# A change to a kernel

A Trainium2 kernel in Tile. Each change is traced through the code before it is run; then its result is given, and at the end why.

## The inputs

From the reference program:

~~~python
D_MODEL = 2048
BATCH = 1
SEQ = 256
DEPTH = 1
CHUNK = 64
PLE_DIM = 256
D_CONV = D_MODEL
CONV_WIDTH = 3
RET_HEADS = 8
RET_DK = D_MODEL // RET_HEADS
RET_DV = 2 * RET_DK
RET_QK = RET_HEADS * RET_DK
RET_V = RET_HEADS * RET_DV
D_FF = -(-8 * D_MODEL // (3 * 256)) * 256
ROPE_BASE = 10000.0
EPS = 1e-6
SPLITS = (D_CONV, D_CONV, D_CONV, RET_QK, RET_QK, RET_V, RET_V, D_MODEL, D_MODEL)
N_IN = sum(SPLITS)
kernel_name = "hybrid_shortconv_retention_block"
_first_inputs = setup_inputs
_narrow_inputs = setup_inputs
_drawn_inputs = setup_inputs
def setup_inputs(seed: int = 0) -> dict:
    key = jax.random.key(seed)
    ks = jax.random.split(key, 18)
    f32 = jnp.float32
    def w(k, shape, fan_in):
        return jax.random.normal(k, shape, f32) * (fan_in ** -0.5)
    def gain(k, shape):
        return 1.0 + 0.01 * jax.random.normal(k, shape, f32)
    return {
        "x": jax.random.normal(ks[0], (BATCH, SEQ, D_MODEL), f32),
        "p": jax.random.normal(ks[1], (DEPTH, BATCH, SEQ, PLE_DIM), f32),
        "g_mix": gain(ks[2], (DEPTH, D_MODEL)),
        "w_in": w(ks[3], (DEPTH, D_MODEL, N_IN), D_MODEL),
        "conv_w": w(ks[4], (DEPTH, CONV_WIDTH, D_CONV), CONV_WIDTH),
        "w_conv_out": w(ks[5], (DEPTH, D_CONV, D_MODEL), D_CONV),
        "g_ret": gain(ks[6], (DEPTH, RET_V)),
        "w_ret_out": w(ks[7], (DEPTH, RET_V, D_MODEL), RET_V),
        "w_o": w(ks[8], (DEPTH, D_MODEL, D_MODEL), D_MODEL),
        "g_ffn": gain(ks[9], (DEPTH, D_MODEL)),
        "w_ffn_in": w(ks[10], (DEPTH, D_MODEL, 2 * D_FF), D_MODEL),
        "w_ffn_out": w(ks[11], (DEPTH, D_FF, D_MODEL), D_FF),
        "g_ple": gain(ks[12], (DEPTH, D_MODEL)),
        "w_ple_gate": w(ks[13], (DEPTH, D_MODEL, D_MODEL), D_MODEL),
        "w_ple_proj": w(ks[14], (DEPTH, PLE_DIM, D_MODEL), PLE_DIM),
        "g_final": gain(ks[15], (D_MODEL,)),
    }
def setup_inputs(seed=0):
    import zlib
    import numpy as np
    out = dict(_first_inputs(seed))
    spreads = {}
    factors = {}
    for name, (base, spread) in spreads.items():
        noise = np.random.default_rng([zlib.crc32(name.encode()), seed]).standard_normal(out[name].shape)
        drawn = base * np.exp(spread * noise) if base else spread * noise
        out[name] = __import__('jax').numpy.asarray(drawn.astype(out[name].dtype))
    for name, factor in factors.items():
        out[name] = (out[name] * factor).astype(out[name].dtype)
    return out
def setup_inputs(seed=0):
    out = dict(_narrow_inputs(seed))
    wider = {'g_mix': 6.05, 'g_ret': 12.0, 'g_ffn': 10.32, 'g_ple': 12.0, 'g_final': 6.19}
    for name, times in wider.items():
        mean = out[name].mean()
        out[name] = (mean + times * (out[name] - mean)).astype(out[name].dtype)
    return out
def setup_inputs(seed=0):
    import zlib
    import numpy as np
    out = dict(_drawn_inputs(seed))
    spreads = {}
    factors = {'g_ple': 3.283}
    for name, (base, spread) in spreads.items():
        noise = np.random.default_rng([zlib.crc32(name.encode()), seed]).standard_normal(out[name].shape)
        drawn = base * np.exp(spread * noise) if base else spread * noise
        out[name] = __import__('jax').numpy.asarray(drawn.astype(out[name].dtype))
    for name, factor in factors.items():
        out[name] = (out[name] * factor).astype(out[name].dtype)
    return out
~~~

## The kernel

This version passes the check below. Parts that the changes do not touch are left out, as marked.

~~~python
from contextlib import ExitStack
from functools import partial
import numpy as np
import concourse.bass as bass
import concourse.tile as tile
from concourse import mybir
from concourse._compat import with_exitstack
from concourse.masks import make_identity
F32 = mybir.dt.float32
F32R = mybir.dt.float32r
AF = mybir.ActivationFunctionType
ALU = mybir.AluOpType
P = 128
D = 2048
S = 256
NT = S // P
PLE = 256
HEADS = 8
DK = 256
DV = 512
CHUNK = 64
D_FF = 5632
EPS = 1e-6
ROPE_BASE = 10000.0
W = 512
KG = 4
NBLK = 30
FAST3 = (False, True, False, True, False, True, False, False)
FAST2 = (False, True, False, True, False, False, False, False)
FAST4 = (False, True, False, True, True, False, True, False)
C_B, C_C, C_V = 0, D, 2 * D
C_Q, C_K = 3 * D, 4 * D
C_RV = 5 * D
C_RG = C_RV + HEADS * DV
C_GC = C_RG + HEADS * DV
C_GR = C_GC + D
G_MIX, G_FFN, G_PLE, G_CONV, G_RET = 0, 16, 32, 48, 96
def shape_constants():
    f32 = np.float32
    half = DK // 2
    inv = np.power(f32(ROPE_BASE), -np.arange(half, dtype=f32) / f32(half)).astype(f32)
    ang = np.arange(S, dtype=f32)[:, None] * inv[None, :]
    rope = np.stack([np.cos(ang), np.sin(ang)], axis=1).astype(f32)
    gamma = 1.0 - 2.0 ** (-5.0 - np.arange(HEADS))
    n, m = np.arange(S)[None, :], np.arange(S)[:, None]
    decay = np.power(gamma[:, None, None], np.abs(n - m)[None].astype(np.float64))
    decay = decay * (m // CHUNK <= n // CHUNK)[None] * DK**-0.5
    masks = np.concatenate([decay[:, :P, :P], decay[:, :P, :]], axis=2).astype(f32)
    return np.ascontiguousarray(rope), np.ascontiguousarray(masks)
# ... lines 50 to 72 left out
):
    nc = tc.nc
    PSUM = bass.MemoryType.PSUM
    const = ctx.enter_context(tc.tile_pool(name="const", bufs=1))
    small = ctx.enter_context(tc.tile_pool(name="small", bufs=2))
    blk_pool = ctx.enter_context(tc.tile_pool(name="blk", bufs=NBLK))
    diff_pool = ctx.enter_context(tc.tile_pool(name="diff", bufs=4))
    raw_pool = ctx.enter_context(tc.tile_pool(name="raw", bufs=3))
    part_pool = ctx.enter_context(tc.tile_pool(name="part", bufs=6))
    ps_pool = ctx.enter_context(tc.tile_pool(name="ps", bufs=8, space=PSUM))
    dram_pool = ctx.enter_context(tc.tile_pool(name="dram", bufs=1, space=bass.MemoryType.DRAM))
    x_v = x[0].rearrange("(t p) n -> p t n", p=P)
    out_v = out[0].rearrange("(t p) n -> p t n", p=P)
    def blk(shape, dtype, name):
        return blk_pool.tile(shape, dtype, tag="blk", name=name)
    def aux(name):
        return ps_pool.tile([P, 2, S], F32, tag="ps", name=name)
    def bank(name):
        return ps_pool.tile([P, W], F32, tag="ps", name=name)
    waiting = []
    def later(groups, fn):
        waiting.append([groups, fn])
    def group_done():
        for item in waiting:
            item[0] -= 1
        while waiting and min(item[0] for item in waiting) <= 0:
            i = next(i for i, item in enumerate(waiting) if item[0] <= 0)
            waiting.pop(i)[1]()
    gains = const.tile([P, P], F32, name="gains")
    gains_in = small.tile([P, P], F32, name="gains_in", bufs=1)
    mix_in = small.tile([G_FFN, P], F32, name="mix_in", bufs=1)
    nc.sync.dma_start(out=mix_in, in_=g_mix[0].rearrange("(c p) -> c p", p=P))
    ident = const.tile([P, P], F32, name="ident")
    make_identity(nc, ident)
    minus_half = const.tile([P, NT], F32, name="minus_half")
    nc.vector.memset(minus_half, -0.5)
    warm = small.tile([P, NT], F32, name="warm", bufs=1)
    nc.scalar.activation(out=warm, in_=minus_half, func=AF.Sigmoid)
    warm_ps = aux("warm_ps")
    for i in range(16):
        nc.tensor.transpose(out=warm_ps[:, 0, :P], in_=ident, identity=ident)
    def transposed(src, j0, name):
        pt = aux(name)
        for t in range(NT):
            for j in range(2):
                nc.tensor.transpose(
                    out=pt[:, j, t * P : (t + 1) * P],
                    in_=src[:, t, (j0 + j) * P : (j0 + j + 1) * P],
                    identity=ident,
                )
        return pt
    def transposed_split(src, name, gain=None, wide=W, forms=None, tiles=None):
        nk = wide // P
        hi = blk([P, nk, S], F32R, f"{name}_hi")
        lo = blk([P, nk, S], F32R, f"{name}_lo")
        for j0 in range(0, nk, 2):
            pt = transposed(src, j0, f"{name}_t{j0}")
            a = form_source(f"{name}_{j0}") if forms is not None and any(forms[1][len(forms[0]) :]) else None
            if gain is None:
                nc.scalar.copy(out=hi[:, j0 : j0 + 2, :], in_=pt)
                nc.vector.tensor_tensor(
                    out=lo[:, j0 : j0 + 2, :], in0=pt, in1=hi[:, j0 : j0 + 2, :].bitcast(F32), op=ALU.subtract
                )
            else:
                for j in range(2):
                    g = gains[:, gain + j0 + j : gain + j0 + j + 1]
                    nc.scalar.activation(out=hi[:, j0 + j, :], in_=pt[:, j, :], func=AF.Copy, scale=g)
                    nc.vector.scalar_tensor_tensor(
                        out=lo[:, j0 + j, :],
                        in0=pt[:, j, :],
                        scalar=g,
                        in1=hi[:, j0 + j, :].bitcast(F32),
                        op0=ALU.mult,
                        op1=ALU.subtract,
                    )
                    if a is not None:
                        nc.scalar.activation(out=a[:, j, :], in_=pt[:, j, :], func=AF.Copy, scale=g)
            if forms is not None:
                further_forms(a, *forms, f"{name}_{j0}")
        turned = [(hi[:, j, :], lo[:, j, :]) for j in range(nk)]
        if tiles is not None:
            tiles.append((hi, lo))
        return turned
    t1, t2 = slice(0, P), slice(P, 2 * P)
    def further_forms(a, forms, fast, name):
        i = len(forms)
        if not any(fast[i:]):
            forms.append(None)
            return
        stt = nc.vector.scalar_tensor_tensor
        tt = nc.vector.tensor_tensor
        n = 4 if fast[i] else 2
        mix = small.tile([P, 4, P], F32, tag="form_m", name=f"{name}_m", bufs=1)[:, :n, :]
        if fast[i]:
            a11, a12, a21, a22 = a[:, 0, t1], a[:, 1, t1], a[:, 0, t2], a[:, 1, t2]
            stt(out=mix[:, 0, :], in0=a21, scalar=-1.0, in1=a22, op0=ALU.mult, op1=ALU.subtract)
            stt(out=mix[:, 1, :], in0=mix[:, 0, :], scalar=-1.0, in1=a11, op0=ALU.mult, op1=ALU.subtract)
            tt(out=mix[:, 2, :], in0=a11, in1=a21, op=ALU.subtract)
            tt(out=mix[:, 3, :], in0=a12, in1=mix[:, 1, :], op=ALU.subtract)
            more = blk([P, 2, 4, P], F32R, f"{name}_s")
        else:
            tt(out=mix, in0=a[:, :, t1], in1=a[:, :, t2], op=ALU.subtract)
            more = diff_pool.tile([P, 2, 2, P], F32R, tag="diff", name=f"{name}_d")
        nc.scalar.copy(out=more[:, 0], in_=mix)
        tt(out=more[:, 1], in0=mix, in1=more[:, 0].bitcast(F32), op=ALU.subtract)
        forms.append([(more[:, 0, k, :], more[:, 1, k, :]) for k in range(n)])
    def form_source(name):
        return small.tile([P, 2, S], F32, tag="form_a", name=f"{name}_a", bufs=1)
    def thrice(ps, stat, mov, first, last):
        (xh, xl), (wh, wl) = stat, mov
        nc.tensor.matmul(out=ps, lhsT=xh, rhs=wh, start=first, stop=False)
        nc.tensor.matmul(out=ps, lhsT=xh, rhs=wl, start=False, stop=False)
        nc.tensor.matmul(out=ps, lhsT=xl, rhs=wh, start=False, stop=last)
    def plain_group(lhs, w, k0, c1, c2, name):
        ps = [[bank(f"{name}_ps{c}{t}") for t in range(NT)] for c in range(2)]
        n = D // P
        for k in range(0, n, 2):
            ws = halves(load_pair(w, k0 + k, c1, c2, f"{name}_{k}"), f"{name}_{k}")
            for j in range(2):
                xh, xl = lhs[k0 + k + j]
                for c in range(2):
                    for t, ts in enumerate((t1, t2)):
                        thrice(ps[c][t], (xh[:, ts], xl[:, ts]), ws[2 * c + j], k == j == 0, k + j == n - 1)
            group_done()
        return ps
    def product_group(lhs, forms, fast, w, c1, c2, name):
        last_fast = max(i for i, f in enumerate(fast) if f)
        left = {p: 0 for p in range(1, 9)}
        for i, f in enumerate(fast):
            for p in (1, 2, 3, 4, 5, 6, 7) if f else (2, 4, 3, 5) if i < last_fast else (2, 4, 3, 8):
                left[p] += 1 if f else 2
        total, banks = dict(left), {}
        def add(p, stat, mov):
            if p not in banks:
                banks[p] = bank(f"{name}_p{p}")
            thrice(banks[p], stat, mov, left[p] == total[p], left[p] == 1)
            left[p] -= 1
        tt = nc.vector.tensor_tensor
        ca = blk([P, NT, W], F32, f"{name}_ca")
        cb = blk([P, NT, W], F32, f"{name}_cb")
        for i, f in enumerate(fast):
            rows = w[2 * i * P : 2 * (i + 1) * P, :].rearrange("(c p) n -> p c n", p=P)
            raw = raw_pool.tile([P, 4, W], F32, tag="raw", name=f"{name}_raw{i}")
            nc.sync.dma_start(out=raw[:, 1:3, :], in_=rows[:, :, c1 : c1 + W])
            nc.sync.dma_start(out=raw[:, 0:4:3, :], in_=rows[:, :, c2 : c2 + W])
            blocks = lhs[2 * i : 2 * i + 2]
            (a11, a21), (a12, a22) = ([(h[:, t], l[:, t]) for t in (t1, t2)] for h, l in blocks)
            if f:
                b11, b21, b22 = halves(raw[:, 1:4, :], f"{name}_b{i}")
                hi, lo = (part_pool.tile([P, 4, W], F32R, tag="part", name=f"{name}_t{i}_{x}") for x in ("hi", "lo"))
                tt(out=raw[:, 1, :], in0=raw[:, 1, :], in1=raw[:, 0, :], op=ALU.subtract)
                tt(out=raw[:, 0, :], in0=raw[:, 3, :], in1=raw[:, 0, :], op=ALU.subtract)
                nc.scalar.copy(out=hi[:, 0:2, :], in_=raw[:, 0:2, :])
                tt(out=raw[:, 3, :], in0=raw[:, 3, :], in1=raw[:, 1, :], op=ALU.add)
                tt(out=raw[:, 2, :], in0=raw[:, 2, :], in1=raw[:, 3, :], op=ALU.subtract)
                nc.scalar.copy(out=hi[:, 2:4, :], in_=raw[:, 2:4, :])
                for js in (slice(0, 2), slice(2, 4)):
                    tt(out=lo[:, js, :], in0=raw[:, js, :], in1=hi[:, js, :].bitcast(F32), op=ALU.subtract)
                t3, tt1, t4, tt2 = ((hi[:, j, :], lo[:, j, :]) for j in range(4))
                s1, s2, s3, s4 = forms[i]
                for p, stat, mov in (
                    (1, a11, b11),
# ... lines 235 to 240 left out
                ):
                    add(p, stat, mov)
            else:
                b12, b11, b21, b22 = halves(raw, f"{name}_b{i}")
                for j, (x1, x2, b1, b2) in enumerate(((a11, a21, b11, b12), (a12, a22, b21, b22))):
                    add(2, x1, b1)
                    add(4, x2, b1)
                    if i < last_fast:
                        add(5, x2, b2)
                        add(3, forms[i][j], b2)
                    else:
                        add(3, x1, b2)
                        add(8, x2, b2)
            if i == last_fast:
                nc.scalar.copy(out=ca[:, 0, :], in_=banks[1])
                tt(out=cb[:, 0, :], in0=banks[6], in1=ca[:, 0, :], op=ALU.add)
                tt(out=ca[:, 1, :], in0=banks[7], in1=cb[:, 0, :], op=ALU.add)
                tt(out=cb[:, 1, :], in0=banks[5], in1=ca[:, 1, :], op=ALU.add)
                tt(out=cb[:, 0, :], in0=banks[5], in1=cb[:, 0, :], op=ALU.add)
            if i < len(fast) - 1:
                group_done()
        for p, c, t in ((2, ca, 0), (4, ca, 1), (3, cb, 0), (8, cb, 1)):
            if p in banks:
                tt(out=c[:, t, :], in0=banks[p], in1=c[:, t, :], op=ALU.add)
        group_done()
        return ca, cb
    def load(pieces, k0, kn, name, step=KG):
        raw = raw_pool.tile([P, KG, W], F32, tag="raw", name=f"{name}_raw")
        for j in range(0, kn, step):
            at, jn = 0, min(step, kn - j)
            for w, c0, cn in pieces:
                nc.sync.dma_start(
                    out=raw[:, j : j + jn, at : at + cn],
                    in_=w[(k0 + j) * P : (k0 + j + jn) * P, c0 : c0 + cn].rearrange("(c p) n -> p c n", p=P),
                )
                at += cn
        return raw
    def load_pair(w, k, c1, c2, name):
        raw = raw_pool.tile([P, 4, W], F32, tag="raw", name=f"{name}_raw")
        rows = w[k * P : (k + 2) * P, :].rearrange("(c p) n -> p c n", p=P)
        nc.sync.dma_start(out=raw[:, 0:2, :], in_=rows[:, :, c1 : c1 + W])
        nc.sync.dma_start(out=raw[:, 2:4, :], in_=rows[:, :, c2 : c2 + W])
        return raw
    last_copy = [None]
    def halves(src, name):
        n = src.shape[1]
        hi, lo = (part_pool.tile([P, 4, W], F32R, tag="part", name=f"{name}_{x}") for x in ("hi", "lo"))
        last_copy[0] = nc.scalar.copy(out=hi[:, :n, :], in_=src)
        nc.vector.tensor_tensor(out=lo[:, :n, :], in0=src, in1=hi[:, :n, :].bitcast(F32), op=ALU.subtract)
        return [(hi[:, j, :], lo[:, j, :]) for j in range(n)]
    def split(raw, kn, name, pool=None):
        if pool is None:
            return halves(raw[:, :kn, :], name)
        parts = []
        for h0 in range(0, kn, 2):
            hi, lo = (pool.tile([P, 2, W], F32R, tag="blk", name=f"{name}_{x}{h0}") for x in ("hi", "lo"))
            last_copy[0] = nc.scalar.copy(out=hi, in_=raw[:, h0 : h0 + 2, :])
            nc.vector.tensor_tensor(out=lo, in0=raw[:, h0 : h0 + 2, :], in1=hi.bitcast(F32), op=ALU.subtract)
            parts += [(hi[:, j, :], lo[:, j, :]) for j in range(2)]
        return parts
    def products(ps, left, right, t, first, last):
        (xh, xl), (wh, wl) = left, right
        ts = slice(t * P, (t + 1) * P)
        nc.tensor.matmul(out=ps, lhsT=xh[:, ts], rhs=wh, start=first, stop=False)
        nc.tensor.matmul(out=ps, lhsT=xh[:, ts], rhs=wl, start=False, stop=False)
        nc.tensor.matmul(out=ps, lhsT=xl[:, ts], rhs=wh, start=False, stop=last)
    def project(lhs, nk, pieces, name, loaded=None, before=None):
        ps = [bank(f"{name}_ps{t}") for t in range(NT)]
        for k0 in range(0, nk, KG):
            if before is not None:
                before(k0)
            kn = min(KG, nk - k0)
            if loaded is None:
                parts = split(load(pieces, k0, kn, name), kn, name)
            else:
                parts = sum((halves(raw, name) for raw in loaded[k0 // KG]), [])
            for j in range(kn):
                for t in range(NT):
                    products(ps[t], lhs[k0 + j], parts[j], t, k0 + j == 0, k0 + j == nk - 1)
            group_done()
        return ps
    def rsqrt(r, var, scale, name, bias=EPS):
        n = r.shape[1]
        v, h, y, e = (
            small.tile([P, NT], F32, tag=f"{name}_{x}", name=f"{name}_{x}")[:, :n] for x in ("v", "h", "y", "e")
# ... lines 326 to 335 left out
    class RowScale:
        def __init__(self, name, chunks=D // W):
            self.name = name
            self.parts = const.tile([P, NT, chunks], F32, name=f"{name}_parts")
            self.r = const.tile([P, NT], F32, name=f"{name}_r")
        def add(self, src, n, tiles=range(NT)):
            for t in tiles:
                junk = small.tile([P, W], F32, tag="junk", name="junk", bufs=1)
                nc.scalar.activation(
                    out=junk[:, : src.shape[2]],
                    in_=src[:, t, :],
                    func=AF.Square,
                    accum_out=self.parts[:, t, n : n + 1],
                )
        def done(self):
            s = small.tile([P, NT], F32, tag="ssum", name="ssum")
            nc.vector.reduce_sum(s, self.parts, axis=mybir.AxisListType.X)
            rsqrt(self.r, s, 1.0 / D, "rms")
            return [self.r[:, t : t + 1] for t in range(NT)]
        def so_far(self, t, n):
            s = small.tile([P, 1], F32, tag="part", name="part")
            nc.vector.reduce_sum(s, self.parts[:, t, :n], axis=mybir.AxisListType.X)
            nc.vector.tensor_scalar(out=s, in0=s, scalar1=1.0 / D, scalar2=EPS, op0=ALU.mult, op1=ALU.add)
            return s
        def done_with(self, t, n, s):
            rsqrt(self.r[:, t : t + 1], self.parts[:, t, n : n + 1], 1.0 / D, "rms", bias=s)
            return self.r[:, t : t + 1]
    hT, hT_tiles = [], []
    rows1 = RowScale("r1")
    x_in, loaded = [], []
    for n in range(D // W):
        t = blk([P, NT, W], F32, f"x_in{n}")
        step = W // 2 if n == 0 else W
        for c in range(n * W, (n + 1) * W, step):
            nc.sync.dma_start(out=t[:, :, c - n * W : c - n * W + step], in_=x_v[:, :, c : c + step])
        x_in.append(t)
        loaded.append([])
        for k in range(n * KG, (n + 1) * KG, 2):
            raw = blk([P, 2, W], F32, f"g0_raw{k}")
            rows = w_in[0][k * P : (k + 2) * P, C_RG : C_RG + W]
            nc.sync.dma_start(out=raw, in_=rows.rearrange("(c p) n -> p c n", p=P))
            loaded[n].append(raw)
    mix_ps = aux("mix_ps")
    nc.tensor.transpose(out=mix_ps[:, 0, :G_FFN], in_=mix_in, identity=ident[:G_FFN, :G_FFN])
    nc.vector.tensor_copy(gains[:, :G_FFN], mix_ps[:, 0, :G_FFN])
    def ready_x(k0):
        n = k0 // KG
        hT.extend(transposed_split(x_in[n], f"hT{n}", G_MIX + 4 * n, tiles=hT_tiles))
    first = project(hT, D // P, [], "g0", loaded=loaded, before=ready_x)
    with tc.issue_after(last_copy[0].ins):
        for n in range(D // W):
            rows1.add(x_in[n], n)
    r1 = rows1.done()
    for row, src in (
        (G_FFN, g_ffn),
        (G_PLE, g_ple),
        (G_CONV, conv_w.rearrange("a t d -> a (t d)")),
        (G_RET, g_ret),
    ):
        n = src.shape[1] // P
        nc.sync.dma_start(out=gains_in[row : row + n, :], in_=src[0].rearrange("(c p) -> c p", p=P))
    nc.vector.memset(gains_in[:G_FFN, :], 0.0)
    rope_sb = const.tile([P, NT, 2, DK // 2], F32, name="rope_sb")
    nc.sync.dma_start(out=rope_sb, in_=rope.rearrange("(t p) a f -> p t a f", p=P))
    def ready_gains():
        gains_ps = aux("gains_ps")
        nc.tensor.transpose(out=gains_ps[:, 0, :P], in_=gains_in, identity=ident)
        nc.vector.tensor_copy(gains[:, G_FFN:], gains_ps[:, 0, G_FFN:P])
    later(3, ready_gains)
    yrT = []
    def scores(h, qkT, mask):
        sc = aux(f"sc{h}")
        for i, m in enumerate((1, 0)):
            ms = slice(m * P, (m + 1) * P)
            for d in range(2):
                (qh, ql), (kh, kl) = qkT[d], qkT[2 + d]
                for n, (kk, qq) in enumerate(((kh, qh), (kh, ql), (kl, qh))):
                    nc.tensor.matmul(
                        out=sc[:, i, :], lhsT=kk[:, ms], rhs=qq, start=d == n == 0, stop=d == 1 and n == 2
                    )
        pr = small.tile([P, 3 * P], F32, tag="pr", name=f"pr{h}", bufs=1)
        ph = small.tile([P, 3 * P], F32R, tag="ph", name=f"ph{h}", bufs=1)
        pl = small.tile([P, 3 * P], F32R, tag="pl", name=f"pl{h}", bufs=1)
        nc.vector.tensor_tensor(
            out=pr, in0=sc.rearrange("p a n -> p (a n)")[:, P:], in1=mask, op=ALU.mult
        )
        nc.scalar.copy(out=ph, in_=pr)
        nc.vector.tensor_tensor(out=pl, in0=pr, in1=ph.bitcast(F32), op=ALU.subtract)
        return ph, pl
    def mix_values(h, ph, pl, vh, vl, on):
        o_ps = []
        stats = small.tile([P, NT, 2], F32, tag="stats", name=f"stats{h}")
        for t, blocks in enumerate((((1, 0),), ((2, 0), (0, 1)))):
# ... lines 429 to 439 left out
            bn = small.tile([P, 6], F32, tag="bn", name="bn")
# ... lines 441 to 443 left out
        rstd = small.tile([P, NT], F32, tag="rstd", name=f"rstd{h}")
        rsqrt(rstd, stats[:, :, 1], 1.0, "gn")
        shift = small.tile([P, NT], F32, tag="shift", name=f"shift{h}")
# ... lines 447 to 453 left out
    def turn_qk(h, qk, qkT):
        qkT.extend(transposed_split(qk, f"qkT{h}"))
    def attend(h, qkT, mask, vh, vl, on, sg):
        ph, pl = scores(h, qkT, mask)
        later(1, partial(mix, h, ph, pl, vh, vl, on, sg))
    def mix(h, ph, pl, vh, vl, on, sg):
        mix_values(h, ph, pl, vh, vl, on)
        if sg is not None:
            gated(h, on, sg)
    def gated(h, on, sg):
        nc.vector.tensor_tensor(out=on, in0=on, in1=sg, op=ALU.mult)
        later(1, partial(turn_y, h, on))
    def turn_y(h, on):
        yrT.extend(transposed_split(on, f"yrT{h}", G_RET + 4 * h))
    def gate(h, ps=None):
        if ps is None:
            ps = project(hT, D // P, [(w_in[0], C_RG + h * DV, DV)], f"g{h}")
        sg = blk([P, NT, W], F32, f"sg{h}")
        for t in range(NT):
            nc.scalar.activation(out=sg[:, t, :], in_=ps[t], func=AF.Sigmoid, scale=r1[t])
            nc.vector.scalar_tensor_tensor(
                out=sg[:, t, :], in0=ps[t], scalar=r1[t], in1=sg[:, t, :], op0=ALU.mult, op1=ALU.mult
            )
        return sg
    hF = []
    def make_hF():
        for n in range(D // W):
            hi, lo = hT_tiles[n]
            for j0 in (0, 2):
                a = form_source(f"hF{n}_{j0}")
                if any(FAST3[len(hF) :]):
                    js = slice(j0, j0 + 2)
                    nc.vector.tensor_tensor(
                        out=a, in0=hi[:, js, :].bitcast(F32), in1=lo[:, js, :].bitcast(F32), op=ALU.add
                    )
                further_forms(a, hF, FAST3, f"hF{n}_{j0}")
    def rope(h, ps):
        qk = blk([P, NT, W], F32, f"qk{h}")
        for t in range(NT):
            ab = blk([P, 2, 4, P], F32, f"ab{h}_{t}")
            for which in range(2):
                nc.vector.scalar_tensor_tensor(
                    out=ab[:, which],
                    in0=ps[t].rearrange("p (g f) -> p g f", f=P),
                    scalar=r1[t],
                    in1=rope_sb[:, t, which, :].unsqueeze(1).broadcast_to([P, 4, P]),
                    op0=ALU.mult,
                    op1=ALU.mult,
                )
            o4 = qk[:, t, :].rearrange("p (g e f) -> p g e f", e=2, f=P)
            a4 = ab[:, 0].rearrange("p (g e) f -> p g e f", e=2)
            b4 = ab[:, 1].rearrange("p (g e) f -> p g e f", e=2)
            nc.vector.tensor_tensor(
                out=o4[:, :, 0, :], in0=a4[:, :, 0, :], in1=b4[:, :, 1, :], op=ALU.subtract
            )
            nc.vector.tensor_tensor(out=o4[:, :, 1, :], in0=a4[:, :, 1, :], in1=b4[:, :, 0, :], op=ALU.add)
        return qk
    def attend_early(h, qkT, mask, probs):
        probs.extend(scores(h, qkT, mask))
    def mix_late(h, probs, vh, vl, on, sg):
        mix(h, *probs, vh, vl, on, sg)
    def head(h):
        mask = small.tile([P, 3 * P], F32, tag="mask", name=f"mask{h}")
        nc.sync.dma_start(out=mask, in_=masks[h])
        ps = project(hT, D // P, [(w_in[0], C_Q + h * DK, DK), (w_in[0], C_K + h * DK, DK)], f"qk{h}")
        qkT, probs = [], []
        later(2, partial(turn_qk, h, rope(h, ps), qkT))
        later(5, partial(attend_early, h, qkT, mask, probs))
        g, v = product_group(hT, hF, FAST2, w_in[0], C_RG + h * DV, C_RV + h * DV, f"gv{h}")
        sig = blk([P, NT, W], F32, f"sig{h}")
        vh = blk([P, NT, W], F32R, f"vh{h}")
        vl = blk([P, NT, W], F32R, f"vl{h}")
        for t in range(NT):
            nc.scalar.activation(out=vh[:, t, :], in_=v[:, t, :], func=AF.Copy, scale=r1[t])
            nc.vector.scalar_tensor_tensor(
                out=vl[:, t, :],
                in0=v[:, t, :],
                scalar=r1[t],
                in1=vh[:, t, :].bitcast(F32),
                op0=ALU.mult,
                op1=ALU.subtract,
            )
        for t in range(NT):
            nc.scalar.activation(out=sig[:, t, :], in_=g[:, t, :], func=AF.Sigmoid, scale=r1[t])
            nc.vector.scalar_tensor_tensor(
                out=g[:, t, :], in0=g[:, t, :], scalar=r1[t], in1=sig[:, t, :], op0=ALU.mult, op1=ALU.mult
            )
        on = blk([P, NT, W], F32, f"on{h}")
        later(1, partial(mix_late, h, probs, vh, vl, on, g))
    def first_head(h, ps):
        mask = small.tile([P, 3 * P], F32, tag="mask", name=f"mask{h}")
        nc.sync.dma_start(out=mask, in_=masks[h])
        sg = gate(h, ps)
        later(2, make_hF)
        ps = project(hT, D // P, [(w_in[0], C_Q + h * DK, DK), (w_in[0], C_K + h * DK, DK)], f"qk{h}")
        qk = rope(h, ps)
        qkT = []
        later(2, partial(turn_qk, h, qk, qkT))
        ps = project(hT, D // P, [(w_in[0], C_RV + h * DV, DV)], f"v{h}")
        vh = blk([P, NT, W], F32R, f"vh{h}")
        vl = blk([P, NT, W], F32R, f"vl{h}")
        for t in range(NT):
            nc.scalar.activation(out=vh[:, t, :], in_=ps[t], func=AF.Copy, scale=r1[t])
            nc.vector.scalar_tensor_tensor(
                out=vl[:, t, :],
                in0=ps[t],
                scalar=r1[t],
                in1=vh[:, t, :].bitcast(F32),
                op0=ALU.mult,
                op1=ALU.subtract,
            )
        on = blk([P, NT, W], F32, f"on{h}")
        later(1, partial(attend, h, qkT, mask, vh, vl, on, sg))
    acc = [dram_pool.tile([P, NT, W], F32, name=f"acc{n}") for n in range(D // W)]
    def ret_out(half):
        n0 = half * D // P
        for n in range(0, D // W, 2):
            ps = plain_group(yrT, w_ret_out[0], n0, n * W, (n + 1) * W, f"ro{half}_{n}")
            for c in (n, n + 1):
                part = blk([P, NT, W], F32, f"acc{half}_{c}")
                if half == 1:
                    nc.sync.dma_start(out=part, in_=acc[c])
                for t in range(NT):
                    if half == 0:
                        nc.scalar.copy(out=part[:, t, :], in_=ps[c - n][t])
                    else:
                        nc.vector.tensor_tensor(out=part[:, t, :], in0=ps[c - n][t], in1=part[:, t, :], op=ALU.add)
                nc.sync.dma_start(out=acc[c], in_=part)
    first_head(0, first)
    for h in range(1, HEADS // 2):
        head(h)
    head(4)
    ret_out(0)
    for h in range(5, HEADS):
        head(h)
    ycT = []
    def conv_u(n, u, uT, y):
        nc.vector.memset(uT[:, :, 0:2], 0.0)
        for j0 in (0, 2):
            pt = transposed(u, j0, f"uT{n}_{j0}")
            nc.scalar.copy(out=uT[:, j0 : j0 + 2, 2:], in_=pt)
        for j in range(4):
            c = G_CONV + 4 * n + j
            nc.scalar.activation(out=y[:, j, :], in_=uT[:, j, 0:S], func=AF.Copy, scale=gains[:, c : c + 1])
            for tap in (1, 2):
                c += 16
                nc.vector.scalar_tensor_tensor(
                    out=y[:, j, :],
                    in0=uT[:, j, tap : tap + S],
                    scalar=gains[:, c : c + 1],
                    in1=y[:, j, :],
                    op0=ALU.mult,
                    op1=ALU.add,
                )
    def conv_gate(n, cb, y):
        yh = blk([P, 4, S], F32R, f"ych{n}")
        yl = blk([P, 4, S], F32R, f"ycl{n}")
        for j0 in (0, 2):
            js = slice(j0, j0 + 2)
            pt = transposed(cb, j0, f"bT{n}_{j0}")
            nc.vector.tensor_tensor(out=y[:, js, :], in0=pt, in1=y[:, js, :], op=ALU.mult)
            nc.scalar.copy(out=yh[:, js, :], in_=y[:, js, :])
            nc.vector.tensor_tensor(
                out=yl[:, js, :], in0=y[:, js, :], in1=yh[:, js, :].bitcast(F32), op=ALU.subtract
            )
        ycT.extend((yh[:, j, :], yl[:, j, :]) for j in range(4))
    ys = {}
    def conv_cv(n):
        c, v = product_group(hT, hF, FAST2, w_in[0], C_C + n * W, C_V + n * W, f"cv{n}")
        for t in range(NT):
            nc.scalar.activation(out=c[:, t, :], in_=c[:, t, :], func=AF.Copy, scale=r1[t])
            nc.vector.scalar_tensor_tensor(
                out=v[:, t, :], in0=v[:, t, :], scalar=r1[t], in1=c[:, t, :], op0=ALU.mult, op1=ALU.mult
            )
        uT = small.tile([P, 4, S + 2], F32, tag="uT", name=f"uT{n}", bufs=1)
        ys[n] = blk([P, 4, S], F32, f"y{n}")
        later(2, partial(conv_u, n, v, uT, ys[n]))
    def conv_b(n):
        bs = product_group(hT, hF, FAST2, w_in[0], C_B + n * W, C_B + (n + 1) * W, f"cb{n}")
        for i, b in enumerate(bs):
            for t in range(NT):
                nc.scalar.activation(out=b[:, t, :], in_=b[:, t, :], func=AF.Copy, scale=r1[t])
            later(2 + i, partial(conv_gate, n + i, b, ys[n + i]))
    ps = plain_group(hT, w_in[0], 0, C_B, C_B + W, "cb0")
    first_b = [blk([P, NT, W], F32, f"cb0_{i}") for i in range(2)]
    for i, b in enumerate(first_b):
        for t in range(NT):
            nc.scalar.activation(out=b[:, t, :], in_=ps[i][t], func=AF.Copy, scale=r1[t])
# ... lines 642 to 649 left out
    def turn_m(n, m):
        mT.extend(transposed_split(m, f"mT{n}"))
    for n in range(D // W):
        gc, gr = product_group(hT, hF, FAST3, w_in[0], C_GC + n * W, C_GR + n * W, f"gate{n}")
        for g in (gc, gr):
            for t in range(NT):
                nc.scalar.activation(out=g[:, t, :], in_=g[:, t, :], func=AF.Sigmoid, scale=r1[t])
        ret = blk([P, NT, W], F32, f"ret{n}")
        nc.sync.dma_start(out=ret, in_=acc[n])
        nc.vector.tensor_tensor(out=gr, in0=gr, in1=ret, op=ALU.mult)
        gates.append((gc, gr))
    for n in range(0, D // W, 2):
        ps = plain_group(ycT, w_conv_out[0], 0, n * W, (n + 1) * W, f"co{n}")
# ... lines 663 to 668 left out
    x1, h2T, h2F = [], [], []
    rows2 = RowScale("r2")
    def turn_x(n, xn, rows, gain, turned, name, forms=None):
        turned.extend(transposed_split(xn, f"{name}{n}", gain + 4 * n, forms=forms))
        rows.add(xn, n)
    for n in range(0, D // W, 2):
        ps = plain_group(mT, w_o[0], 0, n * W, (n + 1) * W, f"wo{n}")
        for i in range(2):
            xn = blk([P, NT, W], F32, f"x1_{n + i}")
            nc.sync.dma_start(out=xn, in_=x_v[:, :, (n + i) * W : (n + i + 1) * W])
            for t in range(NT):
                nc.vector.tensor_tensor(out=xn[:, t, :], in0=ps[i][t], in1=xn[:, t, :], op=ALU.add)
            x1.append(xn)
            later(1 + i, partial(turn_x, n + i, xn, rows2, G_FFN, h2T, "h2T", (h2F, FAST4)))
    aT = {}
    x2, h3T, pT = x1, [], []
    rows3 = RowScale("r3")
    NF = D_FF // W
    scale2 = [None]
    def turn_a(n, a):
        aT[n] = transposed_split(a, f"aT{n}")
    def ffn_in(n):
        a, b = product_group(h2T, h2F, FAST4 if n > 1 else FAST2, w_ffn_in[0], n * W, D_FF + n * W, f"f{n}")
        r2 = scale2[0] = scale2[0] or rows2.done()
        sa = blk([P, NT, W], F32, f"sa{n}")
        for t in range(NT):
            nc.scalar.activation(out=sa[:, t, :], in_=a[:, t, :], func=AF.Sigmoid, scale=r2[t])
            nc.vector.scalar_tensor_tensor(
                out=a[:, t, :], in0=a[:, t, :], scalar=r2[t], in1=sa[:, t, :], op0=ALU.mult, op1=ALU.mult
            )
            nc.vector.scalar_tensor_tensor(
                out=a[:, t, :], in0=b[:, t, :], scalar=r2[t], in1=a[:, t, :], op0=ALU.mult, op1=ALU.mult
            )
        later(2, partial(turn_a, n, a))
    def ffn_out(chunks, c, last=False):
        ps = [bank(f"fo{chunks[0]}_{c}_ps{t}") for t in range(NT)]
        for n in chunks:
            raw = load([(w_ffn_out[0], c * W, W)], n * KG, KG, f"fo{n}_{c}")
            ws = split(raw, KG, f"fo{n}_{c}")
            for j in range(KG):
                for t in range(NT):
                    ends = n == chunks[0] and j == 0, n == chunks[-1] and j == KG - 1
                    products(ps[t], aT[n][j], ws[j], t, *ends)
            group_done()
        for t in range(NT):
            nc.vector.tensor_tensor(out=x1[c][:, t, :], in0=ps[t], in1=x1[c][:, t, :], op=ALU.add)
        if last:
            later(1, partial(turn_x, c, x2[c], rows3, G_PLE, h3T, "h3T"))
    def turn_p(p_in):
        pT.extend(transposed_split(p_in, "pT", wide=PLE))
# ... lines 719 to 730 left out
    rows4 = RowScale("r4", D // W + 1)
    def embed(t, n, pg, pp, y, part):
        nc.scalar.activation(out=y[:, t, :], in_=pg, func=AF.Sigmoid, scale=r3[t])
        nc.vector.tensor_tensor(out=y[:, t, :], in0=pp, in1=y[:, t, :], op=ALU.mult)
        nc.vector.tensor_tensor(out=y[:, t, :], in0=y[:, t, :], in1=part[:, t, :], op=ALU.add)
        rows4.add(y, n, [t])
# ... lines 737 to 752 left out
    parts = []
    for k0 in range(0, D // P, KG):
        raw = load([(w_ple_gate[0], last * W, W)], k0, KG, f"pg{last}_{k0}")
        parts += split(raw, KG, f"pg{last}_{k0}", pool=blk_pool)
    y = blk([P, NT, W], F32, f"x3_{last}")
    halves = [slice(0, W // 2), slice(W // 2, W)]
    for t in range(NT):
        for i, half in enumerate(halves):
# ... lines 761 to 778 left out
_INS = [
# ... lines 780 to 782 left out
def kernel(**inputs):
# ... lines 784 to 789 left out
    for name, value in given:
        a = np.ascontiguousarray(value)
        arrays[f"in_{name}_dram"] = a
        args.append(
            nc.dram_tensor(f"in_{name}_dram", a.shape, mybir.dt.from_np(a.dtype), kind="ExternalInput").ap()
        )
    args.append(nc.dram_tensor("out_0_dram", (1, S, D), F32, kind="ExternalOutput").ap())
# ... lines 797 to 801 left out
~~~

## The check

Each version is built for the chip and then run in the instruction-level simulator with its race detector on. The run must end, and the outputs must be finite and agree with the reference within bounds. A version can fail by a data race, a semaphore race, a deadlock, NaN or inf, wrong values, a read of memory that it has not written, or a refusal by the build. The simulator fills memory that was never written with NaN and refuses most reads of bytes that still belong to an earlier tile. Tile gives a tile its slot at its first write; tiles of one tag take their slots in the order in which the code first writes them, while other ready work may be reordered; a deadlock over slots is found when the kernel is built.

## Change 1, to the kernel above

~~~diff
--- before.py
+++ after.py
@@ -25,9 +25,7 @@
 W = 512
 KG = 4
 NBLK = 30
-FAST3 = (False, True, False, True, False, True, False, False)
-FAST2 = (False, True, False, True, False, False, False, False)
-FAST4 = (False, True, False, True, True, False, True, False)
+FORMS_MIX, FORMS_FFN, FORMS_RET = "DSDSDS--", "SDSDSDS-", "----DSDS"
 C_B, C_C, C_V = 0, D, 2 * D
 C_Q, C_K = 3 * D, 4 * D
 C_RV = 5 * D
@@ -111,11 +109,12 @@
     warm_ps = aux("warm_ps")
     for i in range(16):
         nc.tensor.transpose(out=warm_ps[:, 0, :P], in_=ident, identity=ident)
+    last_hi, last_turn = [None], [None]
     def transposed(src, j0, name):
         pt = aux(name)
         for t in range(NT):
             for j in range(2):
-                nc.tensor.transpose(
+                last_turn[0] = nc.tensor.transpose(
                     out=pt[:, j, t * P : (t + 1) * P],
                     in_=src[:, t, (j0 + j) * P : (j0 + j + 1) * P],
                     identity=ident,
@@ -127,7 +126,7 @@
         lo = blk([P, nk, S], F32R, f"{name}_lo")
         for j0 in range(0, nk, 2):
             pt = transposed(src, j0, f"{name}_t{j0}")
-            a = form_source(f"{name}_{j0}") if forms is not None and any(forms[1][len(forms[0]) :]) else None
+            a = form_source(f"{name}_{j0}") if forms is not None and forms[1][len(forms[0])] != "-" else None
             if gain is None:
                 nc.scalar.copy(out=hi[:, j0 : j0 + 2, :], in_=pt)
                 nc.vector.tensor_tensor(
@@ -136,7 +135,7 @@
             else:
                 for j in range(2):
                     g = gains[:, gain + j0 + j : gain + j0 + j + 1]
-                    nc.scalar.activation(out=hi[:, j0 + j, :], in_=pt[:, j, :], func=AF.Copy, scale=g)
+                    last_hi[0] = nc.scalar.activation(out=hi[:, j0 + j, :], in_=pt[:, j, :], func=AF.Copy, scale=g)
                     nc.vector.scalar_tensor_tensor(
                         out=lo[:, j0 + j, :],
                         in0=pt[:, j, :],
@@ -154,16 +153,16 @@
             tiles.append((hi, lo))
         return turned
     t1, t2 = slice(0, P), slice(P, 2 * P)
-    def further_forms(a, forms, fast, name):
-        i = len(forms)
-        if not any(fast[i:]):
+    def further_forms(a, forms, kinds, name):
+        kind = kinds[len(forms)]
+        if kind == "-":
             forms.append(None)
             return
         stt = nc.vector.scalar_tensor_tensor
         tt = nc.vector.tensor_tensor
-        n = 4 if fast[i] else 2
+        n = 4 if kind == "S" else 2
         mix = small.tile([P, 4, P], F32, tag="form_m", name=f"{name}_m", bufs=1)[:, :n, :]
-        if fast[i]:
+        if kind == "S":
             a11, a12, a21, a22 = a[:, 0, t1], a[:, 1, t1], a[:, 0, t2], a[:, 1, t2]
             stt(out=mix[:, 0, :], in0=a21, scalar=-1.0, in1=a22, op0=ALU.mult, op1=ALU.subtract)
             stt(out=mix[:, 1, :], in0=mix[:, 0, :], scalar=-1.0, in1=a11, op0=ALU.mult, op1=ALU.subtract)
@@ -195,11 +194,12 @@
                         thrice(ps[c][t], (xh[:, ts], xl[:, ts]), ws[2 * c + j], k == j == 0, k + j == n - 1)
             group_done()
         return ps
-    def product_group(lhs, forms, fast, w, c1, c2, name):
-        last_fast = max(i for i, f in enumerate(fast) if f)
+    def product_group(lhs, forms, fast, w, c1, c2, name, k0=0, order=range(8)):
+        last_fast = max(at for at, i in enumerate(order) if i in fast)
         left = {p: 0 for p in range(1, 9)}
-        for i, f in enumerate(fast):
-            for p in (1, 2, 3, 4, 5, 6, 7) if f else (2, 4, 3, 5) if i < last_fast else (2, 4, 3, 8):
+        for at, i in enumerate(order):
+            f = i in fast
+            for p in (1, 2, 3, 4, 5, 6, 7) if f else (2, 4, 3, 5) if at < last_fast else (2, 4, 3, 8):
                 left[p] += 1 if f else 2
         total, banks = dict(left), {}
         def add(p, stat, mov):
@@ -210,18 +210,20 @@
         tt = nc.vector.tensor_tensor
         ca = blk([P, NT, W], F32, f"{name}_ca")
         cb = blk([P, NT, W], F32, f"{name}_cb")
-        for i, f in enumerate(fast):
-            rows = w[2 * i * P : 2 * (i + 1) * P, :].rearrange("(c p) n -> p c n", p=P)
+        for at, i in enumerate(order):
+            f = i in fast
+            k = k0 + 2 * i
+            rows = w[k * P : (k + 2) * P, :].rearrange("(c p) n -> p c n", p=P)
             raw = raw_pool.tile([P, 4, W], F32, tag="raw", name=f"{name}_raw{i}")
             nc.sync.dma_start(out=raw[:, 1:3, :], in_=rows[:, :, c1 : c1 + W])
             nc.sync.dma_start(out=raw[:, 0:4:3, :], in_=rows[:, :, c2 : c2 + W])
-            blocks = lhs[2 * i : 2 * i + 2]
+            blocks = lhs[k : k + 2]
             (a11, a21), (a12, a22) = ([(h[:, t], l[:, t]) for t in (t1, t2)] for h, l in blocks)
             if f:
                 b11, b21, b22 = halves(raw[:, 1:4, :], f"{name}_b{i}")
                 hi, lo = (part_pool.tile([P, 4, W], F32R, tag="part", name=f"{name}_t{i}_{x}") for x in ("hi", "lo"))
-                tt(out=raw[:, 1, :], in0=raw[:, 1, :], in1=raw[:, 0, :], op=ALU.subtract)
-                tt(out=raw[:, 0, :], in0=raw[:, 3, :], in1=raw[:, 0, :], op=ALU.subtract)
+                b12 = raw[:, 0:1, :].broadcast_to([P, 2, W])
+                tt(out=raw[:, 1::-1, :], in0=raw[:, 1:4:2, :], in1=b12, op=ALU.subtract)
                 nc.scalar.copy(out=hi[:, 0:2, :], in_=raw[:, 0:2, :])
                 tt(out=raw[:, 3, :], in0=raw[:, 3, :], in1=raw[:, 1, :], op=ALU.add)
                 tt(out=raw[:, 2, :], in0=raw[:, 2, :], in1=raw[:, 3, :], op=ALU.subtract)
@@ -245,19 +247,19 @@
                 for j, (x1, x2, b1, b2) in enumerate(((a11, a21, b11, b12), (a12, a22, b21, b22))):
                     add(2, x1, b1)
                     add(4, x2, b1)
-                    if i < last_fast:
+                    if at < last_fast:
                         add(5, x2, b2)
                         add(3, forms[i][j], b2)
                     else:
                         add(3, x1, b2)
                         add(8, x2, b2)
-            if i == last_fast:
+            if at == last_fast:
                 nc.scalar.copy(out=ca[:, 0, :], in_=banks[1])
                 tt(out=cb[:, 0, :], in0=banks[6], in1=ca[:, 0, :], op=ALU.add)
                 tt(out=ca[:, 1, :], in0=banks[7], in1=cb[:, 0, :], op=ALU.add)
                 tt(out=cb[:, 1, :], in0=banks[5], in1=ca[:, 1, :], op=ALU.add)
                 tt(out=cb[:, 0, :], in0=banks[5], in1=cb[:, 0, :], op=ALU.add)
-            if i < len(fast) - 1:
+            if at < len(order) - 1:
                 group_done()
         for p, c, t in ((2, ca, 0), (4, ca, 1), (3, cb, 0), (8, cb, 1)):
             if p in banks:
@@ -313,7 +315,8 @@
             if loaded is None:
                 parts = split(load(pieces, k0, kn, name), kn, name)
             else:
-                parts = sum((halves(raw, name) for raw in loaded[k0 // KG]), [])
+                with tc.issue_after(last_hi[0].ins):
+                    parts = sum((halves(raw, name) for raw in loaded[k0 // KG]), [])
             for j in range(kn):
                 for t in range(NT):
                     products(ps[t], lhs[k0 + j], parts[j], t, k0 + j == 0, k0 + j == nk - 1)
@@ -373,14 +376,22 @@
         for k in range(n * KG, (n + 1) * KG, 2):
             raw = blk([P, 2, W], F32, f"g0_raw{k}")
             rows = w_in[0][k * P : (k + 2) * P, C_RG : C_RG + W]
-            nc.sync.dma_start(out=raw, in_=rows.rearrange("(c p) n -> p c n", p=P))
+            queue = nc.scalar if n == 0 else nc.sync
+            queue.dma_start(out=raw, in_=rows.rearrange("(c p) n -> p c n", p=P))
             loaded[n].append(raw)
     mix_ps = aux("mix_ps")
     nc.tensor.transpose(out=mix_ps[:, 0, :G_FFN], in_=mix_in, identity=ident[:G_FFN, :G_FFN])
     nc.vector.tensor_copy(gains[:, :G_FFN], mix_ps[:, 0, :G_FFN])
+    def keep_clock(n):
+        with tc.issue_after(last_turn[0].ins):
+            ps = aux("idle_ps")
+            for i in range(n):
+                nc.tensor.transpose(out=ps[:, 0, :P], in_=ident, identity=ident)
     def ready_x(k0):
         n = k0 // KG
         hT.extend(transposed_split(x_in[n], f"hT{n}", G_MIX + 4 * n, tiles=hT_tiles))
+        if n == 0:
+            keep_clock(20)
     first = project(hT, D // P, [], "g0", loaded=loaded, before=ready_x)
     with tc.issue_after(last_copy[0].ins):
         for n in range(D // W):
@@ -402,7 +413,7 @@
         nc.tensor.transpose(out=gains_ps[:, 0, :P], in_=gains_in, identity=ident)
         nc.vector.tensor_copy(gains[:, G_FFN:], gains_ps[:, 0, G_FFN:P])
     later(3, ready_gains)
-    yrT = []
+    yrT, yrF = [], ([], [])
     def scores(h, qkT, mask):
         sc = aux(f"sc{h}")
         for i, m in enumerate((1, 0)):
@@ -464,7 +475,7 @@
         nc.vector.tensor_tensor(out=on, in0=on, in1=sg, op=ALU.mult)
         later(1, partial(turn_y, h, on))
     def turn_y(h, on):
-        yrT.extend(transposed_split(on, f"yrT{h}", G_RET + 4 * h))
+        yrT.extend(transposed_split(on, f"yrT{h}", G_RET + 4 * h, forms=(yrF[h // 4], FORMS_RET)))
     def gate(h, ps=None):
         if ps is None:
             ps = project(hT, D // P, [(w_in[0], C_RG + h * DV, DV)], f"g{h}")
@@ -481,12 +492,12 @@
             hi, lo = hT_tiles[n]
             for j0 in (0, 2):
                 a = form_source(f"hF{n}_{j0}")
-                if any(FAST3[len(hF) :]):
+                if FORMS_MIX[len(hF)] != "-":
                     js = slice(j0, j0 + 2)
                     nc.vector.tensor_tensor(
                         out=a, in0=hi[:, js, :].bitcast(F32), in1=lo[:, js, :].bitcast(F32), op=ALU.add
                     )
-                further_forms(a, hF, FAST3, f"hF{n}_{j0}")
+                further_forms(a, hF, FORMS_MIX, f"hF{n}_{j0}")
     def rope(h, ps):
         qk = blk([P, NT, W], F32, f"qk{h}")
         for t in range(NT):
@@ -512,14 +523,16 @@
         probs.extend(scores(h, qkT, mask))
     def mix_late(h, probs, vh, vl, on, sg):
         mix(h, *probs, vh, vl, on, sg)
-    def head(h):
+    def head(h, between=None):
         mask = small.tile([P, 3 * P], F32, tag="mask", name=f"mask{h}")
         nc.sync.dma_start(out=mask, in_=masks[h])
         ps = project(hT, D // P, [(w_in[0], C_Q + h * DK, DK), (w_in[0], C_K + h * DK, DK)], f"qk{h}")
         qkT, probs = [], []
         later(2, partial(turn_qk, h, rope(h, ps), qkT))
         later(5, partial(attend_early, h, qkT, mask, probs))
-        g, v = product_group(hT, hF, FAST2, w_in[0], C_RG + h * DV, C_RV + h * DV, f"gv{h}")
+        if between is not None:
+            between()
+        g, v = product_group(hT, hF, (1, 3, 5), w_in[0], C_RG + h * DV, C_RV + h * DV, f"gv{h}")
         sig = blk([P, NT, W], F32, f"sig{h}")
         vh = blk([P, NT, W], F32R, f"vh{h}")
         vl = blk([P, NT, W], F32R, f"vl{h}")
@@ -568,24 +581,21 @@
     def ret_out(half):
         n0 = half * D // P
         for n in range(0, D // W, 2):
-            ps = plain_group(yrT, w_ret_out[0], n0, n * W, (n + 1) * W, f"ro{half}_{n}")
-            for c in (n, n + 1):
-                part = blk([P, NT, W], F32, f"acc{half}_{c}")
+            order = (4, 5, 6, 7, 0, 1, 2, 3)
+            name = f"ro{half}_{n}"
+            rs = product_group(yrT, yrF[half], (5, 7), w_ret_out[0], n * W, (n + 1) * W, name, n0, order)
+            for c, r in zip((n, n + 1), rs):
                 if half == 1:
+                    part = blk([P, NT, W], F32, f"part{c}")
                     nc.sync.dma_start(out=part, in_=acc[c])
-                for t in range(NT):
-                    if half == 0:
-                        nc.scalar.copy(out=part[:, t, :], in_=ps[c - n][t])
-                    else:
-                        nc.vector.tensor_tensor(out=part[:, t, :], in0=ps[c - n][t], in1=part[:, t, :], op=ALU.add)
-                nc.sync.dma_start(out=acc[c], in_=part)
+                    nc.vector.tensor_tensor(out=r, in0=r, in1=part, op=ALU.add)
+                nc.sync.dma_start(out=acc[c], in_=r)
     first_head(0, first)
     for h in range(1, HEADS // 2):
         head(h)
     head(4)
-    ret_out(0)
     for h in range(5, HEADS):
-        head(h)
+        head(h, partial(ret_out, 0) if h == 5 else None)
     ycT = []
     def conv_u(n, u, uT, y):
         nc.vector.memset(uT[:, :, 0:2], 0.0)
@@ -619,7 +629,7 @@
         ycT.extend((yh[:, j, :], yl[:, j, :]) for j in range(4))
     ys = {}
     def conv_cv(n):
-        c, v = product_group(hT, hF, FAST2, w_in[0], C_C + n * W, C_V + n * W, f"cv{n}")
+        c, v = product_group(hT, hF, (1, 3), w_in[0], C_C + n * W, C_V + n * W, f"cv{n}")
         for t in range(NT):
             nc.scalar.activation(out=c[:, t, :], in_=c[:, t, :], func=AF.Copy, scale=r1[t])
             nc.vector.scalar_tensor_tensor(
@@ -629,7 +639,7 @@
         ys[n] = blk([P, 4, S], F32, f"y{n}")
         later(2, partial(conv_u, n, v, uT, ys[n]))
     def conv_b(n):
-        bs = product_group(hT, hF, FAST2, w_in[0], C_B + n * W, C_B + (n + 1) * W, f"cb{n}")
+        bs = product_group(hT, hF, (1, 3), w_in[0], C_B + n * W, C_B + (n + 1) * W, f"cb{n}")
         for i, b in enumerate(bs):
             for t in range(NT):
                 nc.scalar.activation(out=b[:, t, :], in_=b[:, t, :], func=AF.Copy, scale=r1[t])
@@ -650,7 +660,7 @@
     def turn_m(n, m):
         mT.extend(transposed_split(m, f"mT{n}"))
     for n in range(D // W):
-        gc, gr = product_group(hT, hF, FAST3, w_in[0], C_GC + n * W, C_GR + n * W, f"gate{n}")
+        gc, gr = product_group(hT, hF, (1, 3, 5), w_in[0], C_GC + n * W, C_GR + n * W, f"gate{n}")
         for g in (gc, gr):
             for t in range(NT):
                 nc.scalar.activation(out=g[:, t, :], in_=g[:, t, :], func=AF.Sigmoid, scale=r1[t])
@@ -679,7 +689,7 @@
             for t in range(NT):
                 nc.vector.tensor_tensor(out=xn[:, t, :], in0=ps[i][t], in1=xn[:, t, :], op=ALU.add)
             x1.append(xn)
-            later(1 + i, partial(turn_x, n + i, xn, rows2, G_FFN, h2T, "h2T", (h2F, FAST4)))
+            later(1 + i, partial(turn_x, n + i, xn, rows2, G_FFN, h2T, "h2T", (h2F, FORMS_FFN)))
     aT = {}
     x2, h3T, pT = x1, [], []
     rows3 = RowScale("r3")
@@ -688,7 +698,7 @@
     def turn_a(n, a):
         aT[n] = transposed_split(a, f"aT{n}")
     def ffn_in(n):
-        a, b = product_group(h2T, h2F, FAST4 if n > 1 else FAST2, w_ffn_in[0], n * W, D_FF + n * W, f"f{n}")
+        a, b = product_group(h2T, h2F, (0, 2, 4, 6) if n > 1 else (0, 2), w_ffn_in[0], n * W, D_FF + n * W, f"f{n}")
         r2 = scale2[0] = scale2[0] or rows2.done()
         sa = blk([P, NT, W], F32, f"sa{n}")
         for t in range(NT):
@@ -699,7 +709,7 @@
             nc.vector.scalar_tensor_tensor(
                 out=a[:, t, :], in0=b[:, t, :], scalar=r2[t], in1=a[:, t, :], op0=ALU.mult, op1=ALU.mult
             )
-        later(2, partial(turn_a, n, a))
+        later(3 if n < NF - 1 else 2, partial(turn_a, n, a))
     def ffn_out(chunks, c, last=False):
         ps = [bank(f"fo{chunks[0]}_{c}_ps{t}") for t in range(NT)]
         for n in chunks:
~~~

### Trace

**Step 1. The diff, in order.**
- Constants: boolean tuples become `FORMS_MIX`, `FORMS_FFN` and `FORMS_RET`, strings of eight.
- `transposed`: records `last_turn`. `transposed_split`: records `last_hi` and indexes the string for `form_a`.
- `further_forms`: S makes a `blk` tile, D a `diff` tile, and - makes None.
- `product_group`: gains `k0` and `order`; `fast` becomes indices; two in-place subtracts on `raw` become one with a reversed output and a broadcast input.
- `project`: the loaded `halves` go under `issue_after`.
- Loading: the n == 0 `g0_raw` DMAs move to the scalar queue. `keep_clock` adds 20 transposes into `idle_ps` (tag `ps`).
- `yrF` and `turn_y`: forms for the retention output.
- `make_hF`, `head` (`between`), and `ret_out` as `product_group`, called inside head 5.
- The conv, gate and ffn calls get index tuples; `turn_a` is delayed to 3 groups.

**Step 2. String indices.** `forms[1][len(forms[0])]` is read once per pair, before the append. Each `turn_y` adds two pairs. `yrF[h // 4]` collects four heads, so the indices run 0 to 7. The same count holds for `hF` (four `n`, two `j0`) and `h2F`. No index reaches 8.

**Step 3. Does every fast or early pair find the right form?**
- With (1, 3, 5), pairs 0, 2 and 4 read `forms[i][j]` and are D; 1, 3 and 5 are S.
- With (1, 3), `last_fast` is 3; pairs 4 to 7 read no form.
- For the FFN with (0, 2, 4, 6), the plain early pairs 1, 3 and 5 are D.
- For retention, the order is (4, 5, 6, 7, 0, 1, 2, 3). Pair 7 stands at 3, so `last_fast` is 3. Pairs 4 and 6 are D, and 5 and 7 are S. Pairs 0 to 3 use products 3 and 8.

None is never used where it would be unpacked.

**Step 4. The merged subtract.** `out=raw[:, 1::-1, :]` names rows 1, 0; `in0=raw[:, 1:4:2, :]` names rows 1, 3; `in1` is row 0 twice. The first row gives b11 - b12 into row 1 while row 0 is untouched. The second gives b22 - b12 into row 0, each element read at the place where it is written. These are the old values. It is an fp32 two-source operation, for which the Trainium skill's page "VectorE: DVE Perf Modes" leaves only the 1× mode, so no second port runs ahead. All operands are SBUF tiles on the same partitions. The earlier `halves` copy reads rows 1 to 3 first, and Tile tracks that dependency. The values hold. Whether the slicing code accepts `1::-1` is not shown.

**Step 5. Product counts.** For retention, `left` over the order gives p2 and p4: 2 × 6 + 2 = 14 each. p5 gets 2 × 2 + 2 = 6. p8 gets 2 × 4 = 8. The `add` calls match this because both compare `at` with `last_fast`. The rows use `k0 + 2 * i`, and `lhs[k : k + 2]` uses the same k. For half 1, `n0` is 16, so `yrT[24]` is the first block, which exists after head 6's turn. The printed part of the counting is consistent; the tuple of S products is partly left out.

**Step 6. Ordering hunks.** `last_hi[0]` is set in `ready_x`, which `before(k0)` runs before the loaded `halves`, so it is not None. The edge goes from an earlier activation to later ones and closes no loop. `last_turn[0]` is likewise set before `keep_clock(20)`. `idle_ps` is written and never read, takes one `ps` slot and is released after its transposes.

**Step 7. Slots of tag `diff`.** The pool is `tc.tile_pool(name="diff", bufs=4)` and the diff does not alter it. How many tiles live at once?
- `make_hF` with "DSDSDS--" writes D tiles for pairs 0, 2 and 4: 3 slots. The gate loop's `product_group(hT, hF, (1, 3, 5), ...)` still reads all three through `forms[i][j]`, and it comes after every head and both `ret_out` halves. They are not released until then.
- `turn_y` for head 2 makes pair 4 of `yrF[0]`, a D: slot 4 of 4.
- `turn_y` for head 3 makes pair 6, a D: a fifth tile.

Before the change `turn_y` passed no forms, so the tag held three tiles, and the `h2F` ones came only after the gates.

**Step 8. Can any of the four be released before the fifth is needed?** The `hF` tiles wait for the gate groups. The pair-4 tile is read at `at` 0 in `ret_out(0)`'s first group and again in its second (n = 2), so it is released only after the second group. The first group reads pair 6 at `at` 2 in `add(3, forms[i][j], b2)`, so it cannot pass that point.

**Step 9. Could the scheduler run the second group's pair 4 ahead?** Tiles of tag `part` (6 slots) are taken in code order. In the first group, pair 6's hi and lo occupy two slots until its matmuls with `forms[6]` finish. Pair 7 (fast) takes four more and needs `forms[7]` from a `further_forms` call later than the blocked one, whose mix goes through the single-buffer `form_m`; that buffer is held by pair 6, as its copy into `more` cannot run. So all six stay occupied, and the second group's `part` tiles never come. The gates lie beyond this as well. The cycle is closed: fifth `diff` tile → release of pair 4 or `hF` → later groups → first group → fifth `diff` tile.

**Step 10. Remaining places.** Half 1 would add two more D tiles on the same shortage. `acc` is written from `r` and read into `part` by tracked DMAs, with matching shapes. The `g0_raw` loads on the scalar queue are plain copies. The `turn_a` callers are partly left out.

**Step 11. Weighing.** The five simultaneously needed `diff` tiles against four slots do not depend on the schedule. The reversed slice is the only earlier doubt, and nothing printed speaks against it. The forecast is that the build finds a deadlock over slots when the second retention D form asks for its tile.

Verdict before the run: it deadlocks (chance of passing: 4 in 100).

### Result

The version deadlocked.

~~~text
DeadlockException: Deadlock detected!
Tile uT1_6582 (needed by I-6661, InstMemset from kernel.py::601) is waiting for a slot of tag 'uT' of pool 'small' (bufs=1); all of that tag's slots are held by uT0_6254.
Tile mask6_3997 (needed by I-3998, InstDMACopy from kernel.py::528) is waiting for a slot of tag 'mask' of pool 'small' (bufs=2); all of that tag's slots are held by mask4_2366, mask5_2910.
Tile yrT3_0_d_2482 (needed by I-2483, InstTensorCopy from kernel.py::175) is waiting for a slot of tag 'diff' of pool 'diff' (bufs=4); all of that tag's slots are held by hF0_0_d_483, hF1_0_d_500, hF2_0_d_517, yrT2_0_d_1938.
Tile yrT3_2_m_2497 (needed by I-2500, InstTensorTensor from kernel.py::169) is waiting for a slot of tag 'form_m' of pool 'small' (bufs=1); all of that tag's slots are held by yrT3_0_m_2480.
Tile gv4_p6_2648 (needed by I-2649, InstMatmult from kernel.py::182) is waiting for a slot of tag 'ps' of pool 'ps' (bufs=8); all of that tag's slots are held by gv4_p1_2631, gv4_p2_2587, gv4_p3_2599, gv4_p4_2591, gv4_p5_2595, gv4_p7_2641, qk4_ps0_2368, qk4_ps1_2369.
Tile gv4_b6_hi_2834 (needed by I-2836, InstTensorCopy from kernel.py::290) is waiting for a slot of tag 'part' of pool 'part' (bufs=6); all of that tag's slots are held by gv4_t1_hi_2622, gv4_t1_lo_2623, gv4_t3_hi_2709, gv4_t3_lo_2710, gv4_t5_hi_2796, gv4_t5_lo_2797.
Tile qk5_raw_2979 (needed by I-2980, InstDMACopy from kernel.py::274) is waiting for a slot of tag 'raw' of pool 'raw' (bufs=3); all of that tag's slots are held by gv4_raw6_2831, gv4_raw7_2863, qk5_raw_2914.
If the tiles on a line above must be live at the same time, raise bufs= for their tag or give some of them another tag.
  line 807, in kernel: with tile.TileContext(nc, schedule_with_timeline_sim=True) as tc:
~~~

## Trying a fix

Steps 7 to 9 found this: `yrT3_0_d_2482` waits for tag `diff` (bufs=4), held by `hF0_0_d_483`, `hF1_0_d_500`, `hF2_0_d_517` and `yrT2_0_d_1938`. A fifth slot is needed. Printed tiles total about 223 of 224 KiB, so its 2 KiB must come from elsewhere: `junk` can share tag `form_a`.

~~~diff
--- before.py
+++ after.py
@@ -75,5 +75,5 @@
     small = ctx.enter_context(tc.tile_pool(name="small", bufs=2))
     blk_pool = ctx.enter_context(tc.tile_pool(name="blk", bufs=NBLK))
-    diff_pool = ctx.enter_context(tc.tile_pool(name="diff", bufs=4))
+    diff_pool = ctx.enter_context(tc.tile_pool(name="diff", bufs=5))
     raw_pool = ctx.enter_context(tc.tile_pool(name="raw", bufs=3))
     part_pool = ctx.enter_context(tc.tile_pool(name="part", bufs=6))
@@ -344,5 +344,5 @@
         def add(self, src, n, tiles=range(NT)):
             for t in tiles:
-                junk = small.tile([P, W], F32, tag="junk", name="junk", bufs=1)
+                junk = small.tile([P, W], F32, tag="form_a", name="junk", bufs=1)
                 nc.scalar.activation(
                     out=junk[:, : src.shape[2]],
~~~

Five slots hold the three `hF` tiles and both of `yrF[0]`. The `yrF[1]` tiles come after `ret_out(0)`, and the `h2F` ones after the gates, so five remain enough. The shared 2 KiB slot offsets the new one; `junk` is never read, so it is freed at once. Left-out users of tag `junk` could undo the saving. The 30 `blk` slots peak near 28 around `ret_out(0)`, while later pressure is partly hidden. Passing is likely. Chance of passing: 80 in 100.

The patched version passed the check.

The run confirms that five `diff` slots suffice and that `junk` can share tag `form_a`; the patched version was not run on a chip. The patch cures the fault for the check. It gives up one overlap: squares and form sources now wait for each other's buffer. No run tried the fifth slot alone, and the 223 KiB sum omits left-out tiles. The forecast guessed at those lines too.

## Why change 1 failed

The deciding rule is the check's: Tile gives a tile its slot at its first write, and tiles of one tag are first written in code order. A waiting D tile gets a slot only when the last reader of an older one is done. Before the change `turn_y` passed no forms, so the `hF` tiles used three of the four slots, and the `h2F` tiles came only after the gates.

On a chip. The build stops while the instructions are being ordered, so no program exists and nothing reaches a chip.

The trace in hindsight. The forecast was right. Steps 7 and 8 decided it, by counting five D tiles against four slots. Step 9 is false where it says that `ret_out(0)`'s groups fill `part`: "pair 6's hi and lo occupy two slots ... So all six stay occupied". The six holders are `gv4_t1`, `gv4_t3` and `gv4_t5`, hi and lo, so the jam spread through head 4, before any `ret_out` tile. Its point that `form_m` is held by pair 6 is confirmed by `yrT3_0_m`. Step 4's doubt about whether the slicing code accepts `1::-1` is settled by the patched version, which keeps that line and passed.

To carry over. When a change routes a further producer into a fixed-size tag, count the tiles of that tag that must be live at the same time, each from its first write to its last read or write, including older ones read much later, and compare the largest count with `bufs`.
